# A change to a kernel

A Trainium2 kernel in raw Bass. Each change is traced through the code before it is run; then its result is given, and at the end why.

## The inputs

From the reference program:

~~~python
D_MODEL = 1024
BATCH = 1
SEQ = 128
DEPTH = 2
DEC_BATCH = 1
DEC_SEQ = 256
PAST_LEN = 128
GRID_W = 64
N_MIXERS = 2
N_LAYERS_A = (DEPTH + 1) // 2
N_LAYERS_B = DEPTH // 2
CONV_W = 5
CHUNK = 64
E_A = 2 * D_MODEL
H_A = 4
DH_A = E_A // H_A
QKV_BLOCK = 4
E_B = 2 * D_MODEL
P_B = 64
H_B = E_B // P_B
G_B = 4
HG_B = H_B // G_B
D_STATE = 128
MOE_GROUPS = 4
MOE_EXPERTS = 4
TOP_K_E = 2
D_FF_E = 256
ALPHA = (2.0 * DEPTH) ** 0.25
BETA = (8.0 * DEPTH) ** -0.25
EPS = 1e-5
kernel_name = 'hybrid_mlstm_ssd_hmoe_diffusion_step'
~~~

The reference program's inputs, by name, type and shape:

~~~text
x_prompt: float32 [1, 128, 1024]
x_sample: float32 [1, 256, 1024]
state_mlstm_C: float32 [1, 1, 2, 4, 512, 512]
state_mlstm_n: float32 [1, 1, 2, 4, 512]
state_mlstm_m: float32 [1, 1, 2, 4]
state_ssd: float32 [1, 1, 2, 32, 64, 128]
c: float32 [1, 1024]
c_ctx: float32 [1024]
ada_w: float32 [2, 1024, 6144]
ada_b: float32 [2, 6144]
ln_w: float32 [2, 2, 1024]
ln_b: float32 [2, 2, 1024]
a_w_in: float32 [1, 1024, 4096]
a_conv_w: float32 [1, 5, 2048]
a_conv_b: float32 [1, 2048]
a_w_q: float32 [1, 512, 4, 4]
a_w_k: float32 [1, 512, 4, 4]
a_w_v: float32 [1, 512, 4, 4]
a_w_gates: float32 [1, 6144, 16]
a_b_gates: float32 [1, 16]
a_norm_w: float32 [1, 2048]
a_skip: float32 [1, 2048]
a_w_down: float32 [1, 2048, 1024]
b_w_in: float32 [1, 1024, 5184]
b_conv_w: float32 [1, 5, 3072]
b_conv_b: float32 [1, 3072]
b_dt_bias: float32 [1, 2, 32]
b_a_log: float32 [1, 2, 32]
b_d_skip: float32 [1, 32]
b_norm_w: float32 [1, 2048]
b_w_out: float32 [1, 2048, 1024]
moe_w_rg: float32 [2, 1024, 4]
moe_b_rg: float32 [2, 4]
moe_w_re: float32 [2, 4, 1024, 4]
moe_b_re: float32 [2, 4, 4]
moe_w_gate: float32 [2, 4, 4, 1024, 256]
moe_w_up: float32 [2, 4, 4, 1024, 256]
moe_w_down: float32 [2, 4, 4, 256, 1024]
~~~

## The kernel

This version passes the check below. Parts that the changes do not touch are left out, as marked.

~~~python
from contextlib import ExitStack
import concourse.bass as bass
from concourse import mybir
F32 = mybir.dt.float32
BF16 = mybir.dt.bfloat16
F16 = mybir.dt.float16
U32 = mybir.dt.uint32
ALU = mybir.AluOpType
ACT = mybir.ActivationFunctionType
X = mybir.AxisListType.X
P = 128
TP, TS = 128, 256
T = TP + TS
NT = T // P
STREAMS = ((0, TP), (TP, T))
D = 1024
KD = D // P
E2 = 2048
KE = E2 // P
DEPTH = 2
ALPHA = (2.0 * DEPTH) ** 0.25
EPS = 1e-5
# ... lines 23 to 25 left out
H = 4
DH = E2 // H
KH = DH // P
G = 4
HG = 8
PH = 64
# ... lines 32 to 39 left out
NPAIR = NEXP // 2
OCH = 32
NOC = P // OCH
MAXO = 20
MAXOQ = MAXO // NOC
RING = 6
ARENA = 37120
SLAB = 1024
# ... lines 48 to 53 stand in the diff
        def sb(name, cols, parts=P):
            return ctx.enter_context(nc.sbuf_tensor(name, [parts, cols], F32))
        sems = {}
        def sem(name):
            if name not in sems:
                sems[name] = ctx.enter_context(nc.semaphore(name))
            return sems[name]
# ... lines 61 to 63 left out
        def v3(ap, n):
            return ap.rearrange("p (n c) -> p n c", n=n)
        def v4(ap, a, b):
            return ap.rearrange("p (a b c) -> p a b c", a=a, b=b)
# ... lines 68 to 74 left out
        ident = sb("ident", P)
        ones = sb("ones", P)
        ones_d = sb("ones_d", P)
        strip_f = sb("strip_f", 3 * P)
        strip_b = sb("strip_b", 3 * P)
        gates_w = sb("gates_w", (3 * KE + 1) * 16)
# ... lines 81 to 86 left out
        dt_bias = sb("dt_bias", 1, 64)
# ... lines 88 to 91 left out
        before = ctx.enter_context(nc.sbuf_tensor("before", [P, P], BF16))
        ones_b = ctx.enter_context(nc.sbuf_tensor("ones_b", [P, P], BF16))
        tok_no = ctx.enter_context(nc.sbuf_tensor("tok_no", [P, 4], F16))
        slots = ctx.enter_context(nc.sbuf_tensor("slots", [P, 2 * NT], U32))
# ... lines 96 to 101 stand in the diff
        c_wi = sm[:, 160:176].rearrange("p (t d h) -> p t d h", t=2, d=2)
        c_nM = sm[:, 176:200].rearrange("p (t d h) -> p t d h", t=NT, d=2)
        c_fl = sm[:, 200:224].rearrange("p (t d h) -> p t d h", t=NT, d=2)
# ... lines 105 to 116 left out
        at = [0]
        def region(cols, start=None):
            if start is not None:
                at[0] = start
            a = at[0]
            at[0] += cols
            assert at[0] <= ARENA, at[0]
            return arena[:, a:a + cols], a
        a_xc, _ = region(KE * T, 0)
        a_xc = v3(a_xc, KE)
        xu_r, xu_at = region(KE * W_PAD)
        a_xu = v3(xu_r, KE)
        q_r, _ = region(KE * T)
        a_qT = v3(q_r, KE)
        a_sz = v3(q_r, KE)
        k_r, _ = region(KE * T)
        a_kT = v3(k_r, KE)
        v_r, _ = region(NT * E2)
        a_v = v3(v_r, NT)
        scan_at = at[0]
        e_r, _ = region(2 * 2 * 5 * P)
        a_E = v4(e_r, 2, 2)
        a_pT, _ = region(5 * P)
# ... lines 140 to 146 left out
        blockmask, _ = region(P)
        ada_early, ada_late = v3(a_cst[:, 0, :], 2), v3(gates_w[:, 0:512], 2)
        ada_rows = lambda s: (ada_early if s < 24 else ada_late)[:, s % 2, :]
        nrow = e_r[0:32, 0:P]
# ... lines 151 to 155 left out
        a_nM = v3(region(2 * T)[0][0:H, :], 2)
        a_wi = v3(region(2 * T)[0][0:H, :], 2)
# ... lines 158 to 186 stand in the diff
        l_v = region(T)[0]
# ... lines 188 to 191 left out
        sel_r, _ = region(2 * NT * MAXO * OCH // 2)
        m_sel = sel_r[:, 0:NT * NEXP * CAP // 2].bitcast(BF16).rearrange("p (t s) -> p t s", t=NT)
        m_sel2 = sel_r.bitcast(BF16).rearrange("p (i t s) -> p i t s", i=2, t=NT)
        m_rows = sel_r[:, 0:T]
# ... lines 196 to 200 left out
        m_L = v3(region(NT * 20)[0], NT)
# ... lines 202 to 234 left out
        b_nw = lambda c: par[:, 2, 88 + c:89 + c]
# ... lines 236 to 240 left out
        def add(kind, w, c0, quarters=(0, 1)):
# ... lines 242 to 312 left out
        filled = sem("filled")
        n_filled = [0]
        group = {}
# ... lines 316 to 320 left out
        def read(stage):
            return sem(stage + "_read")
        def w_used(l):
            return sem(f"w_used_{l}")
        def claim(pe, stage, bank=None, evictions=1, freed_at=None):
            k = stage_n.get(stage, 0)
            stage_n[stage] = k + 1
            if bank is None:
                bank = next_bank[0] % ring_banks[0]
                next_bank[0] += 1
            if occupant[bank]:
                pe.wait_ge(*occupant[bank])
            occupant[bank] = freed_at or (read(stage), evictions * (k + 1))
            return (stage, k, bank), banks[bank]
        def finish(ins, key=None):
            n_filled[0] += 1
            ins.then_inc(filled, 1)
            if key:
                group[key[:2]] = (key[2], n_filled[0])
        def spend(ins, l, key=None):
# ... lines 341 to 344 left out
        def await_bank(eng, stage, k):
            b, n = group[stage, k]
            eng.wait_ge(filled, n)
            return banks[b]
# ... lines 349 to 353 left out
        mm = nc.tensor.matmul
        @block.tensor
        def _(pe):
# ... lines 357 to 391 left out
            def project(stage, kind, ready, with_ada=False):
                keys = [claim(pe, stage) for _ in range(2)]
                for half in (0, 1):
                    n, w = slab(kind)
                    w = v3(w, 4)
                    for j in (0, 1):
                        for k in range(4):
                            ready(4 * half + k)
                            last = mm(keys[j][1][:, 0:T], w[:, k, P * j:P * j + P], hT[:, 4 * half + k, :],
                                      start=half == 0 and k == 0, stop=half == 1 and k == 3, skip_group_check=True)
                        if half or j:
                            finish(last, keys[j][0] if half else None)
                    used(n)
                    if with_ada:
                        ada_slab()
# ... lines 407 to 423 left out
            def layer_norm(n):
# ... lines 425 to 430 left out
                for k in range(KD):
                    pe.wait_ge(sem("sq_ready"), KD * n + k + 1)
                    last = mm(ps[:, 0:T], ones_d[:, :], hT[:, k, :], start=k == 0, stop=k == KD - 1)
# ... lines 434 to 448 stand in the diff
                              start=False, stop=True)
# ... lines 450 to 605 left out
            for _ in range(8):
# ... lines 607 to 616 stand in the diff
# ... lines 617 to 628 left out
            for c in range(KE):
                pe.wait_ge(sem("bd_ready"), c + 1)
                pe.wait_ge(sem("xc_ready"), c + 1)
                for i, st in enumerate(("qT", "kT", "vT")):
# ... lines 633 to 637 left out
                    else:
                        for (t0, t1), o in zip(STREAMS, (PAD, TP + 3 * PAD)):
                            last = mm(ps[:, t0:t1], a_bd[:, c % 2, i].rearrange("p b c -> p (b c)"),
                                      a_xu[:, c, o:o + t1 - t0], start=True, stop=True)
                    finish(last, key)
# ... lines 643 to 649 stand in the diff
            def decays(h):
                for d in range(2):
                    key, ps = claim(pe, "abc")
                    finish(mm(ps[:, 0:T], ident[0:H, h:h + 1].to_broadcast([H, P]), a_a[:, d, :],
                              start=True, stop=True), key)
            def scores(h):
# ... lines 656 to 671 left out
# ... lines 672 to 678 stand in the diff
# ... lines 679 to 684 left out
            for h in range(H):
# ... lines 686 to 731 left out
                for d in range(2):
                    for j in range(KH):
                        last = mm(ps[:, KH * d + j:KH * d + j + 1], a_kw[:, d, P * j:P * j + P], ones[:, 0:1],
# ... lines 735 to 741 stand in the diff
            def head_back(c):
                key, ps = claim(pe, "hn")
                pe.wait_ge(sem("hn_ready"), NT * (c // KH + 1))
                for t in range(NT):
# ... lines 746 to 752 stand in the diff
# ... lines 753 to 760 left out
# ... lines 761 to 767 stand in the diff
# ... lines 768 to 806 left out
            def new_state(n):
                g, d = divmod(n, 2)
                pe.wait_ge(sem("wx_ready"), n + 1)
                key, ps = claim(pe, "sn", bank=7)
                for i in range(4):
                    last = mm(ps[:, P * i:P * i + P], b_wx[:, d, P * i:P * i + P], b_Bt[:, g, :],
                              start=True, stop=True)
                finish(last, key)
            z_at_work = {}
            def z_part(n):
# ... lines 817 to 823 stand in the diff
                n_slab_z, w = z_at_work[half]
                for k in range(2 * part, 2 * part + 2):
                    last = mm(ps[:, 0:T], v3(w, 4)[:, k % 4, P * (c % 2):P * (c % 2) + P], hT[:, k, :],
                              start=k == 0, stop=k == KD - 1, skip_group_check=True)
# ... lines 828 to 835 stand in the diff
                    for r in range(2):
# ... lines 837 to 898 stand in the diff
# ... lines 899 to 965 left out
        def _(pool):
            pl = nc.gpsimd
            n_link = [0]
            def link(ins):
                n_link[0] += 1
                ins.then_inc(sem("pool_step"), 1)
                pool.wait_ge(sem("pool_step"), n_link[0])
# ... lines 973 to 1082 left out
                        ).then_inc(sem(f"gathered{t}"), 16)
# ... lines 1084 to 1092 stand in the diff
                    pl.tensor_tensor(out=b_wx[:, d, :].rearrange("p (h c) -> p h c", h=HG),
# ... lines 1094 to 1099 stand in the diff
            ac = nc.scalar.activation
            n_link = [0]
            def link(ins):
                n_link[0] += 1
                ins.then_inc(sem("act_step"), 1)
                act.wait_ge(sem("act_step"), n_link[0])
# ... lines 1106 to 1136 left out
                last.then_inc(sem("h_ready"), 1)
# ... lines 1138 to 1149 left out
                act.wait_ge(sem("h_ready"), k + 1)
                ac(xT[:, k, :], xT[:, k, :], ACT.Copy, scale=ALPHA).then_inc(sem("x_scaled"), 1)
            act.wait_ge(sem("pads"), 1)
            def conv_silu(c, cbuf, bias, out, ready):
                act.wait_ge(sem("conv_ready"), c + 1)
                ac(out[:, 0:TP], cbuf[:, 0:TP], ACT.Silu, bias=bias)
                ac(out[:, TP:T], cbuf[:, TP + 2 * PAD:], ACT.Silu, bias=bias).then_inc(sem(ready), 1)
            def padded(dst, ps, stage):
                ac(dst[:, PAD:PAD + TP], ps[:, 0:TP], ACT.Copy)
                ac(dst[:, TP + 3 * PAD:T + 3 * PAD], ps[:, TP:T], ACT.Copy).then_inc(read(stage), 1)
# ... lines 1160 to 1166 stand in the diff
                    ada_row(8 + c)
            conv_silu(KE - 1, a_cbuf[:, (KE - 1) % 2, :], a_cb(KE - 1), a_xc[:, KE - 1, :], "xc_ready")
            for c in range(KE):
                ps = await_bank(act, "qT", c)
                ac(a_qT[:, c, :], ps[:, 0:T], ACT.Copy).then_inc(read("qT"), 1)
                ps = await_bank(act, "vT", c)
                if c >= 2:
                    act.wait_ge(filled, group["v", c - 2][1])
# ... lines 1175 to 1191 left out
                    ac(a_E[:, h % 2, d, :], a_E[:, h % 2, d, :], ACT.Exp).then_inc(sem("e_ready"), 1)
            weights_exp(0)
            for h in range(H):
# ... lines 1195 to 1208 left out
                for d in range(2):
                    for j in range(KH):
# ... lines 1211 to 1214 left out
                        ac(a_cst[:, n % 2, :], ps[:, :], ACT.Copy).then_inc(read("cn"), 1)
                        act.wait_ge(read("cn"), n + 1)
                        act.dma_start(o_["C"][0, 0, d, h, P * j:P * j + P, :],
# ... lines 1218 to 1231 stand in the diff
                ada_row(s)
            def layer_norm(n, l, i, after):
                for k in range(KD):
                    act.wait_ge(read("mean"), KD * n + k + 1)
                    ac(hT[:, k, :], xT[:, k, :], ACT.Square).then_inc(sem("sq_ready"), 1)
                ps = await_bank(act, "var", n)
                ac(l_rs, ps[:, 0:T], ACT.Sqrt, bias=eps[:, :]).then_inc(read("var"), 1)
# ... lines 1239 to 1246 left out
                        act.wait_ge(sem("h_ready"), KD * (n + 1) + k + 1)
# ... lines 1248 to 1320 left out
            def b_silu(c):
                out, w = (b_bc[:, c, :], 16 + c) if c < 8 else (b_xs[:, c - 8, :], c - 8)
                act.wait_ge(sem("conv_ready"), KE + c + 1)
                cb = b_cbuf[:, c % 2, :]
                ac(out[:, 0:TP], cb[:, 0:TP], ACT.Silu, bias=b_cbias(w))
                ac(out[:, TP:T], cb[:, TP + 2 * PAD:], ACT.Silu, bias=b_cbias(w)).then_inc(sem("xs_ready"), 1)
            for c in range(24):
# ... lines 1328 to 1331 left out
                if c:
# ... lines 1333 to 1338 stand in the diff
                ps = await_bank(act, "h0", c)
                ac(b_h0[:, c // 4, 512 * (c % 4):512 * (c % 4) + 512], ps[:, :], ACT.Copy).then_inc(read("h0"), 1)
            ps = await_bank(act, "Bt", 0)
            ac(b_Bt.rearrange("p g n -> p (g n)"), ps[:, :], ACT.Copy).then_inc(read("Bt"), 1)
            for c in range(KE):
                ps = await_bank(act, "xt", c)
                ac(b_x[:, :, P * c:P * c + P], v3(ps[:, 0:T], NT), ACT.Copy).then_inc(read("xt"), 1)
            def new_state(n):
                g, d = divmod(n, 2)
                ps = await_bank(act, "sn", n)
                if n >= 2:
                    act.wait_ge(sem(f"out{n % 2}"), 16 * (OUT_C + n // 2))
                ac(b_st[:, n % 2, :], ps[:, :], ACT.Copy).then_inc(read("sn"), 1)
# ... lines 1352 to 1389 stand in the diff
            layer_norm(3, 1, 1, None)
# ... lines 1391 to 1404 left out
        def _(dve):
# ... lines 1406 to 1412 left out
            def link(ins):
                step(ins)
                settle()
# ... lines 1416 to 1430 left out
            def conv(c, src, dst, w, ready):
                last = ve.tensor_scalar(dst, src[:, 0:W_PAD - 2 * PAD], w(0), None, ALU.mult)
                for j in range(1, TAPS):
                    link(last)
                    last = ve.scalar_tensor_tensor(out=dst, in0=src[:, j:j + W_PAD - 2 * PAD], scalar=w(j), in1=dst,
# ... lines 1436 to 1442 stand in the diff
            ada(1, 0, 16, 48)
            for c in range(KE):
                ps = await_bank(dve, "kT", c)
# ... lines 1446 to 1453 stand in the diff
                                 ALU.add).then_inc(read("grow"), 1)
# ... lines 1455 to 1475 left out
            for d in range(2):
                end = TP - 1 if d == 0 else 0
                step(ve.tensor_tensor(out=m_new[:, d:d + 1], in0=a_b[:, d, end:end + 1], in1=a_nM[:, d, end:end + 1],
# ... lines 1479 to 1490 stand in the diff
                s = (strip_f, strip_b)[d]
                return s[:, P:2 * P] if t == 0 else s[:, P:3 * P] if t == 1 else s[:, 0:2 * P]
            def weights(h):
                E = a_E[:, h % 2]
                if h >= 2:
                    dve.wait_ge(filled, group["pT", 2 * h - 3][1])
# ... lines 1497 to 1508 left out
                            dve.wait_ge(sem("e_ready"), 2 * h + d + 1)
# ... lines 1510 to 1540 left out
            for h in range(H):
# ... lines 1542 to 1567 left out
# ... lines 1568 to 1575 stand in the diff
                for t in range(NT):
                    n = NT * h + t
                    hh = a_h[:, t, DH * h:DH * h + DH]
# ... lines 1579 to 1581 left out
            for c in range(KE):
                ps = await_bank(dve, "hn", c)
                xc = a_xc[:, c, :]
# ... lines 1585 to 1591 stand in the diff
                for v, (t0, t1) in enumerate(STREAMS):
# ... lines 1593 to 1622 left out
            def first_max(src, mx, out, tmp):
# ... lines 1624 to 1627 left out
# ... lines 1628 to 1638 stand in the diff
# ... lines 1639 to 1755 left out
# ... lines 1756 to 1764 stand in the diff
# ... lines 1765 to 1781 left out
            for d in range(2):
                q = slice(32 * d, 32 * d + 32)
# ... lines 1784 to 1795 stand in the diff
# ... lines 1796 to 1803 left out
            ps = await_bank(dve, "bcol", 0)
            step(ve.tensor_scalar(b_col[:, 0:192], ps[:, 0:192], -1.0, None, ALU.mult))
            ve.tensor_copy(b_col[:, 192:384], ps[:, 192:384]).then_inc(read("bcol"), 1)
            ps = await_bank(dve, "bcol", 1)
            step(ve.tensor_copy(b_col[:, 512:576], ps[:, 0:64]))
# ... lines 1809 to 1834 stand in the diff
                    dve.wait_ge(sem("inter_ready"), 2 * g + i - 2)
                ps = await_bank(dve, "inter", 4 * g + i)
                c0 = 384 + 64 * (t - 1) + 32 * d + HG * g
                out = b_part if d else b_inter[:, g % 2, t - 1, :]
                ve.tensor_tensor(out=out.rearrange("p (h c) -> p h c", h=HG), in0=ps.rearrange("p (h c) -> p h c", h=HG),
                                 in1=bc(b_col[:, c0:c0 + HG], PH), op=ALU.mult).then_inc(read("inter"), 1)
                if d:
# ... lines 1842 to 1881 stand in the diff
                ps = await_bank(dve, "yB", m)
# ... lines 1883 to 1901 left out
    arrays, ins, outs = {}, {}, {}
    def rows(w):
        w = np.asarray(w).reshape(DEPTH, NEXP, -1, P, w.shape[-1])
        return w.transpose(0, 1, 3, 2, 4)
# ... lines 1906 to 1912 left out
        ins[name] = nc.dram_tensor("in_" + name, a.shape, mybir.dt.from_np(a.dtype), kind="ExternalInput").ap()
# ... lines 1914 to 1918 left out
~~~

## The check

Each version is built for the chip and then run in the instruction-level simulator with its race detector on. The run must end, and the outputs must be finite and agree with the reference within bounds. A version can fail by a data race, a semaphore race, a deadlock, NaN or inf, wrong values, a read of memory that it has not written, or a refusal by the build. The simulator fills memory that was never written with NaN and refuses most reads of bytes that still belong to an earlier tile.

## Change 1, to the kernel above

~~~diff
--- before.py
+++ after.py
@@ -48,6 +48,8 @@
 MSLAB = 2048
 MRING = 12
 MSLABS = 6 * NPAIR
+ZT = 8
+SQ_LAG = 14
 def program(nc, i_, o_):
     ctx = ExitStack()
     with ctx:
@@ -96,6 +98,7 @@
         tok_at = ctx.enter_context(nc.sbuf_tensor("tok_at", [P, NPAIR + MAXOQ + 1], U32))
         plan = ctx.enter_context(nc.sbuf_tensor("plan", [1, MAXO + 1], mybir.dt.int32))
         htok = nc.dram_tensor("htok", [T, D], F32, kind="Internal").ap()
+        acs_dram = nc.dram_tensor("acs_rows", [2, G * HG, T], F32, kind="Internal").ap()
         yg = nc.dram_tensor("yg", [NEXP * CAP + MAXO * OCH, D], F32, kind="Internal").ap()
         sm = sb("sm", 308)
         nT = sm[:, 128:160].rearrange("p (d h j) -> p d h j", d=2, h=H)
@@ -158,29 +161,34 @@
         a_fl = v3(region(2 * T)[0][0:H, :], 2)
         a_a = v3(gates_w[0:H, 0:2 * T], 2)
         a_grow = a_cbuf[0:96, 0, 0:T]
+        SEGMENTS = (((0, 0, P, 0), (1, P, 2 * P, TP), (2, 3 * P, P, 2 * P)),
+                    ((0, 0, P, 0), (1, P, P, TP), (2, 2 * P, 2 * P, TP)))
         prow = v3(region(5 * P, scan_at)[0], 5)
         x_tok = v3(region(NT * D, 0)[0], NT)
         b_xs = v3(region(KE * T, 0)[0], KE)
         b_bc = v3(region(2 * G * T)[0], 2 * G)
         bx_r, _ = region(NT * E2)
         b_x = v3(bx_r, NT)
-        b_sq = v3(bx_r, KE)
         _, y_at = region(NT * E2)
         b_h0 = v3(region(2 * E2)[0], 2)
-        z_r, z_at = region(KE * T)
-        b_z = v3(z_r, KE)
+        z_r, z_at = region(ZT * T)
+        b_z = v3(z_r, ZT)
+        b_row = region(3 * 2 * T)[0].rearrange("p (s u t) -> p s u t", s=3, u=2)
+        xdt_0, _ = region(2 * NT * P)
         b_acs = region(T)[0][0:64, :]
         b_col = region(9 * 64)[0]
         b_E = v4(region(4 * 512)[0], 2, 2)
-        b_cb = v3(region(2 * 5 * P)[0], 2)
+        b_cb = v4(region(2 * 2 * 512)[0], 2, 2)
         b_inter = region(2 * 2 * 512, y_at + 2 * P * KD)[0].rearrange("p (g t c) -> p g t c", g=2, t=2)
-        acs_parts = v3(gates_w[0:64, 0:3 * T // 2].bitcast(mybir.dt.bfloat16), 3)
-        ident_b = gates_w[0:64, 3 * T // 2:3 * T // 2 + 32].bitcast(mybir.dt.bfloat16)
+        b_sq = v3(gates_w[:, 0:2 * T], 2)
         b_pre = v3(region(4 * W_PAD, y_at)[0], 4)
         b_cbuf = v3(region(2 * (W_PAD - 2 * PAD))[0], 2)
         b_dt, b_u, b_l, b_eq, b_es = (region(T)[0][0:64, :] for _ in range(5))
         b_Bt = v3(region(G * P)[0], G)
         b_part = region(512)[0]
+        xdt_1, _ = region(2 * NT * P)
+        assert at[0] <= y_at + NT * E2
+        b_xdt = [v4(x, 2, NT) for x in (xdt_0, xdt_1)]
         b_wx = v3(region(2 * E2 // G, y_at)[0], 2)
         b_st = v3(region(2 * 512)[0], 2)
         b_t = v3(region(2 * 512, KE * T)[0], 2)
@@ -434,15 +442,15 @@
                 finish(last, key)
             def moe(l):
                 L = f"_{l}"
-                key, ps = claim(pe, "rows")
+                key, ps = claim(pe, "logits")
                 for k in range(KD):
                     pe.wait_ge(sem("h_ready"), 8 * (2 * l + 1) + k + 1)
                     o, j = (KD * l + k) * 20, k % 4
                     last = mm(ps[32 * j:32 * j + 32, 0:T], route_all[:, o:o + 32], hT[:, k, :],
                               start=k < 4, stop=k >= 4)
                 finish(last, key)
-                pe.wait_ge(read("rows"), l + 1)
-                key, ps = claim(pe, "route")
+                pe.wait_ge(read("logits"), 2 * l + 1)
+                key, ps = claim(pe, "logits")
                 for t in range(NT):
                     mm(ps[:, 20 * t:20 * t + 20], m_rows[:, P * t:P * t + P], pick[:, 0:20], start=True, stop=False)
                     last = mm(ps[:, 20 * t:20 * t + 20], ones[0:1, :], route_b[0:1, 20 * l:20 * l + 20],
@@ -607,10 +615,10 @@
                 ada_slab()
             ada_turn()
             for s in range(8):
-                project("xu", "xu", lambda k: pe.wait_ge(sem("h_ready"), k + 1) if s == 0 else None, True)
+                project("in", "xu", lambda k: pe.wait_ge(sem("h_ready"), k + 1) if s == 0 else None, True)
             ada_turn()
             ring_banks[0] = 6
-            gkey, gps = claim(pe, "gates", bank=6)
+            gkey, gps = claim(pe, "single", bank=6)
             def gates(c):
                 pe.wait_ge(read("qT"), c + 1)
                 pe.wait_ge(read("kT"), c + 1)
@@ -643,7 +651,7 @@
                 if c:
                     gates(c - 1)
             gates(KE - 1)
-            pe.wait_ge(read("gates"), 1)
+            pe.wait_ge(read("single"), 1)
             for kind in range(4):
                 key, ps = claim(pe, "grow")
                 finish(mm(ps[0:H, 0:T], pick[0:96, 4 * kind:4 * kind + 4], a_grow, start=True, stop=True), key)
@@ -672,7 +680,7 @@
                 finish(last, key)
             scores(0)
             pe.wait_ge(sem("rows_ready"), 1)
-            key, ps = claim(pe, "col")
+            key, ps = claim(pe, "single")
             for q, src in enumerate((a_nM, a_wi, a_fl)):
                 for t in range(NT):
                     for d in range(2):
@@ -735,7 +743,7 @@
                                   start=True, stop=True)
                 finish(last, key)
             pe.wait_ge(read("nn"), H)
-            key, ps = claim(pe, "nrow")
+            key, ps = claim(pe, "single")
             finish(nc.tensor.transpose(ps[0:32, 0:P], sm[:, 128:160], ident[:, :]), key)
             group["scan_done", 0] = n_filled[0]
             ring_banks[0] = 5
@@ -746,7 +754,7 @@
                     last = nc.tensor.transpose(ps[:, P * t:P * t + P], a_h[:, t, P * c:P * c + P], ident[:, :])
                 finish(last, key)
             for s in range(8):
-                project("z", "z", lambda k: None, True)
+                project("in", "z", lambda k: None, True)
                 if s:
                     head_back(2 * s - 2)
                     head_back(2 * s - 1)
@@ -761,7 +769,7 @@
             layer_norm(1)
             n, w = slab("dt")
             w = v3(w[:, 0:KD * 64], KD)
-            key, ps = claim(pe, "dt")
+            key, ps = claim(pe, "single")
             for k in range(KD):
                 pe.wait_ge(sem("h_ready"), 16 + k + 1)
                 last = mm(ps[0:64, 0:T], w[:, k, :], hT[:, k, :], start=k == 0, stop=k == KD - 1)
@@ -817,7 +825,7 @@
                 c, part = divmod(n, 4)
                 half = part // 2
                 if part == 0:
-                    z_at_work["key"] = claim(pe, "zb", bank=4)
+                    z_at_work["key"] = claim(pe, "in", bank=c % 2)
                 if c % 2 == 0 and part % 2 == 0:
                     z_at_work[half] = slab("zb")
                 key, ps = z_at_work["key"]
@@ -828,8 +836,8 @@
                 finish(last, key if part == 3 else None)
                 if c % 2 and part % 2:
                     used(n_slab_z)
-            def products(g, which, bank):
-                key, ps = claim(pe, "cb", bank=bank)
+            def products(g, which):
+                key, ps = claim(pe, "cb", bank=7, evictions=2)
                 if which == "cbP":
                     last = mm(ps[:, 0:TP], b_bc[:, g, 0:TP], b_bc[:, G + g, 0:TP], start=True, stop=True)
                 else:
@@ -837,62 +845,53 @@
                         last = mm(ps[:, TS * r:TS * r + TS], b_bc[:, g, TP + P * r:TP + P * r + P],
                                   b_bc[:, G + g, TP:T], start=True, stop=True)
                 finish(last, key)
-            def cached(g, i, bank):
+            def cached(g, i):
                 d, t = i // 2, i % 2 + 1
-                key, ps = claim(pe, "inter", bank=bank)
+                key, ps = claim(pe, "inter", bank=4 + i % 2)
                 finish(mm(ps[:, :], b_bc[:, G + g, P * t:P * t + P], b_h0[:, d, 512 * g:512 * g + 512],
                           start=True, stop=True), key)
-            def broadcast(n):
-                head, d = divmod(n, 2)
-                key, ps = claim(pe, "acsb", bank=n % 4)
-                row = 32 * d + head
-                for i in range(3):
-                    last = mm(ps[:, 0:T], ident_b[:, row:row + 1].to_broadcast([64, P]), acs_parts[:, i, :],
-                              start=i == 0, stop=i == 2)
-                finish(last, key)
-            products(0, "cbP", 7)
-            products(0, "cbS", 6)
+            def squares(c):
+                pe.wait_ge(sem("gsq_ready"), c + 1)
+                last = mm(msq_ps[:, 0:T], ones_d[:, :], b_sq[:, c % 2, :], start=c == 0, stop=c == KE - 1)
+                finish(last, msq_key if c == KE - 1 else None)
+                group["squared", c] = n_filled[0]
+            products(0, "cbP")
+            products(0, "cbS")
             for i in range(4):
-                cached(0, i, 4 + i % 2)
-            for n in range(3):
-                broadcast(n)
-            y_key = None
-            for n in range(2 * G * HG):
-                head, d = divmod(n, 2)
-                g, hh = divmod(head, HG)
-                if n + 3 < 2 * G * HG:
-                    broadcast(n + 3)
-                if n % 4 == 0:
-                    y_key, y_ps = claim(pe, "y", bank=5 + n // 4 % 2)
+                cached(0, i)
+            msq_key, msq_ps = claim(pe, "single", bank=6)
+            for m in range(2 * KE):
+                c, d = divmod(m, 2)
+                g, u = divmod(m, HG)
+                if d == 0:
+                    y_key, y_ps = claim(pe, "y", bank=2 + c % 2)
                     pe.wait_ge(sem("inter_ready"), 2 * g + 2)
                     for t in (1, 2):
-                        mm(y_ps[:, P * t:P * t + P], b_inter[:, g % 2, t - 1, PH * hh:PH * hh + P], ident[:, :],
+                        mm(y_ps[:, P * t:P * t + P], b_inter[:, g % 2, t - 1, P * (c % 4):P * (c % 4) + P], ident[:, :],
                            start=t == 1, stop=False, skip_group_check=True)
-                pe.wait_ge(sem("w_ready"), n + 1)
-                rows = slice(PH * (head % 2), PH * (head % 2) + PH)
+                z_part(2 * m)
+                pe.wait_ge(sem("xdt_ready"), m + 1)
+                pe.wait_ge(sem("w_ready"), m + 1)
                 for i, (q0, w, o, r) in enumerate((((0, P, 0, 0), (TP, 2 * P, P, 1), (TP + P, P, 3 * P, 2)),
                                                    ((0, P, 0, 0), (TP, P, P, 1), (TP, 2 * P, 2 * P, 2)))[d]):
-                    last = mm(y_ps[rows, q0:q0 + w], b_x[:, r, PH * head:PH * head + PH],
-                              b_E[:, hh % 2, d, o:o + w], start=False, stop=d == 1 and i != 1,
-                              skip_group_check=True)
-                finish(last, y_key if n % 4 == 3 else None)
-                group["w_used", n] = n_filled[0]
-                z_part(n)
-                u = n % (2 * HG)
+                    for h in range(2):
+                        last = mm(y_ps[PH * h:PH * h + PH, q0:q0 + w], b_xdt[c % 2][:, d, r, PH * h:PH * h + PH],
+                                  b_E[:, h, d, o:o + w], start=False, stop=d == 1 and i != 1,
+                                  skip_group_check=True)
+                finish(last, y_key if d else None)
+                group["w_used", m] = n_filled[0]
+                z_part(2 * m + 1)
                 if g + 1 < G:
-                    if u in (1, 3, 5, 7):
-                        cached(g + 1, u // 2, 7)
-                    elif u == 9:
-                        products(g + 1, "cbP", 7)
-                    elif u == 12:
-                        products(g + 1, "cbS", 7)
-                elif u % 2:
-                    new_state(u // 2)
-            key, ps = claim(pe, "msq")
-            for c in range(KE):
-                pe.wait_ge(sem("gsq_ready"), c + 1)
-                last = mm(ps[:, 0:T], ones_d[:, :], b_sq[:, c, :], start=c == 0, stop=c == KE - 1)
-            finish(last, key)
+                    if u < 4:
+                        cached(g + 1, u)
+                    elif u < 6:
+                        products(g + 1, ("cbP", "cbS")[u - 4])
+                else:
+                    new_state(u)
+                if m >= SQ_LAG and (m - SQ_LAG) % 2 == 0:
+                    squares((m - SQ_LAG) // 2)
+            for c in range((2 * KE - SQ_LAG + 1) // 2, KE):
+                squares(c)
             group["rms_done", 0] = n_filled[0]
             project_back("yB", "out", b_xs, lambda k: pe.wait_ge(sem("gB_ready"), k + 1))
             layer_norm(2)
@@ -1084,9 +1083,22 @@
             moe(0)
             pool.wait_ge(sem("h_ready"), 17)
             pl.memset(b_pre.rearrange("p k t -> p (k t)"), 0.0).then_inc(sem("pads"), 1)
+            def xdt(c):
+                pool.wait_ge(read("xt"), c + 1)
+                if c >= 2:
+                    pool.wait_ge(filled, group["y", c - 2][1])
+                for d in range(2):
+                    for h in range(2):
+                        o = 192 + 32 * d + 2 * c + h
+                        ins = pl.tensor_tensor(out=b_xdt[c % 2][:, d, :, PH * h:PH * h + PH],
+                                               in0=b_x[:, :, P * c + PH * h:P * c + PH * h + PH],
+                                               in1=b_col[:, o:o + 129:64].unsqueeze(2).to_broadcast([P, NT, PH]),
+                                               op=ALU.mult)
+                    ins.then_inc(sem("xdt_ready"), 1)
             pool.wait_ge(read("bcol"), 2)
+            for c in range(13):
+                xdt(c)
             for g in range(G):
-                pool.wait_ge(read("xt"), 4 * g + 4)
                 for d in range(2):
                     if g:
                         pool.wait_ge(filled, group["sn", 2 * (g - 1) + d][1])
@@ -1094,6 +1106,8 @@
                                      in0=b_x[:, 0, 512 * g:512 * g + 512].rearrange("p (h c) -> p h c", h=HG),
                                      in1=b_col[:, 512 + 32 * d + HG * g:512 + 32 * d + HG * g + HG]
                                      .unsqueeze(2).to_broadcast([P, HG, PH]), op=ALU.mult).then_inc(sem("wx_ready"), 1)
+                if g + 13 < KE:
+                    xdt(g + 13)
             moe(1)
         @block.scalar
         def _(act):
@@ -1160,7 +1174,7 @@
             for c in range(KE):
                 if c % 2 == 0:
                     ada_row(8 + c)
-                padded(a_xu[:, c, :], await_bank(act, "xu", c), "xu")
+                padded(a_xu[:, c, :], await_bank(act, "in", c), "in")
                 if c:
                     conv_silu(c - 1, a_cbuf[:, (c - 1) % 2, :], a_cb(c - 1), a_xc[:, c - 1, :], "xc_ready")
                 if c % 2:
@@ -1218,14 +1232,14 @@
                                       a_cst[:, n % 2, :]).then_inc(sem(f"out{n % 2}"), 16)
             act.wait_ge(sem("hvar_ready"), 1)
             ac(h_rs, h_rs, ACT.Sqrt).then_inc(sem("sqrt_ready"), 1)
-            act.wait_ge(read("nrow"), 1)
+            act.wait_ge(read("single"), 3)
             act.dma_start(o_["n"][0, 0].rearrange("d h (j p) -> (d h j) p", p=P), nrow[:, :]).then_inc(sem("out_mn"), 16)
             act.wait_ge(sem("out0"), 16 * OUT_C)
             for c in range(KE):
                 if c % 2 == 0:
                     ada_row(24 + c)
-                ps = await_bank(act, "z", c)
-                ac(a_sz[:, c, :], ps[:, 0:T], ACT.Silu).then_inc(read("z"), 1)
+                ps = await_bank(act, "in", KE + c)
+                ac(a_sz[:, c, :], ps[:, 0:T], ACT.Silu).then_inc(read("in"), 1)
                 if c % 2:
                     ada_row(24 + c)
             for s in range(40, 48):
@@ -1333,6 +1347,7 @@
                     b_silu(c - 1)
             b_silu(23)
             act.wait_ge(sem("acs_ready"), 1)
+            act.dma_start(acs_dram.rearrange("d h t -> (d h) t"), b_acs).then_inc(sem("acs_out"), 16)
             ac(b_u[:, 0:TP], b_acs[:, 0:TP], ACT.Exp, bias=acs_end, scale=-1.0).then_inc(sem("row_exps"), 1)
             ac(b_es[:, TP:T], b_acs[:, TP:T], ACT.Exp).then_inc(sem("row_exps"), 1)
             for c in range(8):
@@ -1352,38 +1367,61 @@
                 act.wait_ge(read("sn"), n + 1)
                 act.dma_start(o_["s"][0, 0, d, HG * g:HG * g + HG].rearrange("(k j) p n -> (j p) k n", j=2),
                               v3(b_st[:, n % 2, :], 4)).then_inc(sem(f"out{n % 2}"), 16)
-            def products(g, which):
-                if g >= 2:
-                    act.wait_ge(sem("w_ready"), 2 * HG * (g - 1))
-                ps = await_bank(act, "cb", 2 * g + (which == "cbS"))
-                if which == "cbP":
-                    ac(b_cb[:, g % 2, 0:P], ps[:, 0:P], ACT.Copy).then_inc(read("cb"), 1)
-                else:
-                    ac(b_cb[:, g % 2, P:5 * P], ps[:, :], ACT.Copy).then_inc(read("cb"), 1)
+            def rows(m):
+                c, d = divmod(m, 2)
+                act.dma_start(b_row[:, m % 3], acs_dram[d:d + 1, 2 * c:2 * c + 2, :].to_broadcast([P, 2, T])).then_inc(
+                    sem(f"row_in{m % 3}"), 16)
+            def decays(m):
+                c, d = divmod(m, 2)
+                act.wait_ge(sem(f"row_in{m % 3}"), 16 * (m // 3 + 1))
+                if m >= 2:
+                    act.wait_ge(filled, group["w_used", m - 2])
+                for h in range(2):
+                    for t, o, w, s0 in SEGMENTS[d]:
+                        at = 64 * t + 32 * d + 2 * c + h
+                        ins = ac(b_E[:, h, d, o:o + w], b_row[:, m % 3, h, s0:s0 + w], ACT.Exp, bias=b_col[:, at:at + 1])
+                ins.then_inc(sem("e_ready"), 1)
             def z_tile(c):
-                ps = await_bank(act, "zb", c)
-                ac(b_z[:, c, :], ps[:, 0:T], ACT.Silu).then_inc(read("zb"), 1)
-            products(0, "cbP")
-            products(0, "cbS")
-            for n in range(2 * G * HG):
-                act.wait_ge(read("acsb"), n + 1)
-                e = b_E[:, n // 2 % 2, n % 2, :]
-                ac(e, e, ACT.Exp).then_inc(sem("e_ready"), 1)
-                g, u = divmod(n, 2 * HG)
-                if g + 1 < G and u in (12, 15):
-                    products(g + 1, "cbP" if u == 12 else "cbS")
-                if n % 4 == 1 and n > 4:
-                    z_tile(n // 4 - 1)
-                if g == G - 1 and u >= 4 and u % 2 == 0:
-                    new_state(u // 2 - 2)
+                ps = await_bank(act, "in", 2 * KE + c)
+                if c >= ZT:
+                    act.wait_ge(sem("g_ready"), c - ZT + 1)
+                func = ACT.Silu if c == KE - 1 else ACT.Copy
+                ac(b_z[:, c % ZT, :], ps[:, 0:T], func).then_inc(read("in"), 1)
+            def z_silu(c0, c1):
+                act.wait_ge(read("in"), 2 * KE + c1)
+                zs = b_z[:, c0 % ZT:c0 % ZT + c1 - c0, :]
+                ac(zs, zs, ACT.Silu).then_inc(sem("z_silu"), 1)
+            def normed(c):
+                act.wait_ge(sem("g_ready"), c + 1)
+                if c >= 2:
+                    act.wait_ge(filled, group["squared", c - 2])
+                ac(b_sq[:, c % 2, :], b_xs[:, c, :], ACT.Square).then_inc(sem("gsq_ready"), 1)
+                ac(b_xs[:, c, :], b_xs[:, c, :], ACT.Copy, scale=b_nw(c)).then_inc(sem("gB_ready"), 1)
+            act.wait_ge(sem("acs_out"), 16)
+            rows(0)
+            rows(1)
+            act.wait_ge(read("bcol"), 2)
+            for m in range(2 * KE):
+                decays(m)
+                if m + 2 < 2 * KE:
+                    if m:
+                        act.wait_ge(sem("e_ready"), 2 * H + m)
+                    rows(m + 2)
+                if m % 2 and m >= 3:
+                    z_tile((m - 3) // 2)
+                if m in (9, 17, 25):
+                    z_silu((m - 9) // 2, (m - 1) // 2)
+                if m >= 12 and m % 2 == 0:
+                    normed((m - 12) // 2)
+                if m >= 26:
+                    new_state(m - 26)
+            z_silu(12, 15)
+            z_tile(KE - 1)
             new_state(6)
-            z_tile(KE - 1)
             new_state(7)
-            for c in range(KE):
-                act.wait_ge(sem("g_ready"), c + 1)
-                ac(b_sq[:, c, :], b_xs[:, c, :], ACT.Square).then_inc(sem("gsq_ready"), 1)
-                ac(b_xs[:, c, :], b_xs[:, c, :], ACT.Copy, scale=b_nw(c)).then_inc(sem("gB_ready"), 1)
-            act.wait_ge(read("msq"), 1)
+            for c in range(10, KE):
+                normed(c)
+            act.wait_ge(read("single"), 5)
             ac(l_rs, l_v, ACT.Sqrt).then_inc(sem("sqrt_ready"), 1)
             layer_norm(2, 1, 0, (1, 24, False))
             moe(1)
@@ -1436,7 +1474,7 @@
                                                    op0=ALU.mult, op1=ALU.add)
                 last.then_inc(sem(ready), 1)
             for c in range(KE):
-                dve.wait_ge(read("xu"), c + 1)
+                dve.wait_ge(read("in"), c + 1)
                 if c >= 2:
                     dve.wait_ge(sem("xc_ready"), c - 1)
                 conv(c, a_xu[:, c, :], a_cbuf[:, c % 2, :], lambda j: a_cw(j, c), "conv_ready")
@@ -1446,8 +1484,8 @@
                 ve.tensor_copy(a_kT[:, c, :], ps[:, 0:T]).then_inc(read("kT"), 1)
                 ps = await_bank(dve, "v", c)
                 ve.tensor_copy(a_v[:, :, P * c:P * c + P], v3(ps[:, 0:T], NT)).then_inc(read("v"), 1)
-            ps = await_bank(dve, "gates", 0)
-            ve.tensor_copy(a_grow, ps[0:96, 0:T]).then_inc(read("gates"), 1)
+            ps = await_bank(dve, "single", 0)
+            ve.tensor_copy(a_grow, ps[0:96, 0:T]).then_inc(read("single"), 1)
             for kind in range(4):
                 ps = await_bank(dve, "grow", kind)
                 ve.tensor_scalar(a_rowG[:, kind, :], ps[0:H, 0:T], b_gates[:, kind:kind + 1], None,
@@ -1479,12 +1517,12 @@
                                       op=ALU.add))
             link(ve.scalar_tensor_tensor(out=a_fl, in0=a_nM, scalar=-1.0, in1=a_b, op0=ALU.mult, op1=ALU.subtract))
             ve.tensor_scalar(a_nM, a_nM, -1.0, None, ALU.mult).then_inc(sem("gate_m"), 1)
-            ps = await_bank(dve, "col", 0)
+            ps = await_bank(dve, "single", 1)
             link(ve.tensor_scalar(c_wi.rearrange("p t d h -> p (t d h)"), ps[:, 32:48], DH ** -0.5, None, ALU.mult))
             step(ve.tensor_copy(c_nM.rearrange("p t d h -> p (t d h)"), ps[:, 0:24]))
             step(ve.tensor_copy(c_wk, ps[:, 72:80]))
-            ve.tensor_copy(c_fl.rearrange("p t d h -> p (t d h)"), ps[:, 48:72]).then_inc(read("col"), 1)
-            dve.wait_ge(read("col"), 1)
+            ve.tensor_copy(c_fl.rearrange("p t d h -> p (t d h)"), ps[:, 48:72]).then_inc(read("single"), 1)
+            dve.wait_ge(read("single"), 2)
             settle()
             TILES = ((0, 0, P), (1, P, TS), (2, P + TS, TS))
             def strip(d, t):
@@ -1568,8 +1606,8 @@
                 ps = await_bank(dve, "nn", h)
                 ve.tensor_copy(nT[:, :, h, :], ps[:, 0:8].rearrange("p (d j) -> p d j", d=2)).then_inc(read("nn"), 1)
             ve.tensor_scalar(h_rs, h_mv[:, :, 1], EPS, None, ALU.add).then_inc(sem("hvar_ready"), 1)
-            ps = await_bank(dve, "nrow", 0)
-            ve.tensor_copy(nrow[:, :], ps[0:32, 0:P]).then_inc(read("nrow"), 1)
+            ps = await_bank(dve, "single", 2)
+            ve.tensor_copy(nrow[:, :], ps[0:32, 0:P]).then_inc(read("single"), 1)
             dve.wait_ge(sem("sqrt_ready"), 1)
             link(ve.reciprocal(h_rs, h_rs))
             for h in range(H):
@@ -1585,7 +1623,7 @@
                 ve.scalar_tensor_tensor(out=xc, in0=ps[:, 0:T], scalar=a_nw(c), in1=xc, op0=ALU.mult,
                                         op1=ALU.add).then_inc(read("hn"), 1)
                 dve.wait_ge(read("hn"), c + 1)
-                dve.wait_ge(read("z"), c + 1)
+                dve.wait_ge(read("in"), KE + c + 1)
                 ve.tensor_tensor(out=xc, in0=xc, in1=a_sz[:, c, :], op=ALU.mult).then_inc(sem("gA_ready"), 1)
             def residual(n, l, gate, m, src, done, permuted=False):
                 dve.wait_ge(sem("x_scaled"), KD * n + m + 1)
@@ -1628,11 +1666,11 @@
                 link(ve.tensor_tensor(out=out, in0=tmp, in1=bc(r_mp, 4), op=ALU.is_equal))
             def moe(l):
                 L = f"_{l}"
-                ps = await_bank(dve, "rows", l)
-                ve.tensor_copy(m_rows, ps[:, 0:T]).then_inc(read("rows"), 1)
-                ps = await_bank(dve, "route", l)
-                ve.tensor_copy(m_L.rearrange("p t c -> p (t c)"), ps[:, 0:60]).then_inc(read("route"), 1)
-                dve.wait_ge(read("route"), l + 1)
+                ps = await_bank(dve, "logits", 2 * l)
+                ve.tensor_copy(m_rows, ps[:, 0:T]).then_inc(read("logits"), 1)
+                ps = await_bank(dve, "logits", 2 * l + 1)
+                ve.tensor_copy(m_L.rearrange("p t c -> p (t c)"), ps[:, 0:60]).then_inc(read("logits"), 1)
+                dve.wait_ge(read("logits"), 2 * l + 2)
                 lg, le = m_L[:, :, 0:4], m_L[:, :, 4:20].rearrange("p t (g e) -> p t g e", g=NG)
                 first_max(lg, r_mx, r_ohg, r_t4)
                 ve.tensor_tensor(out=r_eg, in0=lg, in1=bc(r_mx, 4), op=ALU.subtract).then_inc(sem("route_a"), 1)
@@ -1756,9 +1794,9 @@
             layer_norm(0, 0, 0, (0, 24, False))
             moe(0)
             layer_norm(1, 0, 1, (1, 0, True))
-            ps = await_bank(dve, "dt", 0)
-            ve.tensor_scalar(b_dt, ps[0:64, 0:T], dt_bias[:, :], None, ALU.add).then_inc(read("dt"), 1)
-            dve.wait_ge(read("dt"), 1)
+            ps = await_bank(dve, "single", 3)
+            ve.tensor_scalar(b_dt, ps[0:64, 0:T], dt_bias[:, :], None, ALU.add).then_inc(read("single"), 1)
+            dve.wait_ge(read("single"), 4)
             ve.scalar_tensor_tensor(out=b_u, in0=b_dt, scalar=-1.0, in1=b_dt, op0=ALU.mult,
                                     op1=ALU.min).then_inc(sem("softplus_x"), 1)
             dve.wait_ge(sem("softplus_ln"), 2)
@@ -1784,12 +1822,6 @@
                 end = TP - 1 if d == 0 else 0
                 ins = ve.tensor_copy(acs_end[q, :], b_acs[q, end:end + 1])
             ins.then_inc(sem("acs_ready"), 1)
-            link(ve.tensor_copy(ident_b, ident[0:64, 0:64]))
-            link(ve.tensor_copy(b_l, b_acs))
-            for i in range(3):
-                link(ve.tensor_copy(acs_parts[:, i, :], b_l))
-                if i < 2:
-                    link(ve.tensor_tensor(out=b_l, in0=b_l, in1=acs_parts[:, i, :], op=ALU.subtract))
             def rows_done():
                 dve.wait_ge(sem("row_exps"), 2)
                 ve.tensor_tensor(out=b_es[:, 0:TP], in0=b_u[:, 0:TP], in1=b_dt[:, 0:TP],
@@ -1809,26 +1841,17 @@
             ve.tensor_copy(b_col[:, 384:512], ps[:, 64:192]).then_inc(read("bcol"), 1)
             dve.wait_ge(read("bcol"), 2)
             settle()
-            nacs = lambda t, r: b_col[:, 64 * t + r:64 * t + r + 1]
-            dtc = lambda t, r: b_col[:, 192 + 64 * t + r:193 + 64 * t + r]
-            def segments(g, d):
-                cb = b_cb[:, g % 2, :]
-                if d == 0:
-                    return ((0, 0, P, 0, strip_b[:, P:2 * P], cb[:, 0:P]),
-                            (1, P, 2 * P, TP, strip_b[:, P:3 * P], cb[:, P:3 * P]),
-                            (2, 3 * P, P, 2 * P, strip_b[:, P:2 * P], cb[:, 4 * P:5 * P]))
-                return ((0, 0, P, 0, strip_f[:, P:2 * P], cb[:, 0:P]),
-                        (1, P, P, TP, strip_f[:, P:2 * P], cb[:, P:2 * P]),
-                        (2, 2 * P, 2 * P, TP, strip_f[:, 0:2 * P], cb[:, 3 * P:5 * P]))
-            def args(n):
-                head, d = divmod(n, 2)
-                if n >= 4:
-                    dve.wait_ge(filled, group["w_used", n - 4])
-                ps = await_bank(dve, "acsb", n)
-                for t, o, w, s0, mask, _ in segments(0, d):
-                    ins = ve.scalar_tensor_tensor(out=b_E[:, head % 2, d, o:o + w], in0=ps[:, s0:s0 + w],
-                                                  scalar=nacs(t, 32 * d + head), in1=mask, op0=ALU.add, op1=ALU.min)
-                ins.then_inc(read("acsb"), 1)
+            strips = ((strip_b[:, P:2 * P], strip_b[:, P:3 * P], strip_b[:, P:2 * P]),
+                      (strip_f[:, P:2 * P], strip_f[:, P:2 * P], strip_f[:, 0:2 * P]))
+            def masked(g, which):
+                ps = await_bank(dve, "cb", 2 * g + which)
+                for d in range(2):
+                    for i, (t, o, w, s0) in enumerate(SEGMENTS[d]):
+                        if (t > 0) == which:
+                            q0 = s0 if t == 0 else s0 - TP + TS * (t - 1)
+                            ins = ve.scalar_tensor_tensor(out=b_cb[:, g % 2, d, o:o + w], in0=strips[d][i], scalar=-1.0,
+                                                          in1=ps[:, q0:q0 + w], op0=ALU.is_ge, op1=ALU.mult)
+                    ins.then_inc(read("cb"), 1)
             def cached(g, i):
                 d, t = i // 2, i % 2 + 1
                 if d and (g or i > 2):
@@ -1842,40 +1865,49 @@
                     dve.wait_ge(read("inter"), 4 * g + i + 1)
                     both = b_inter[:, g % 2, t - 1, :]
                     ve.tensor_tensor(out=both, in0=both, in1=b_part, op=ALU.add).then_inc(sem("inter_ready"), 1)
-            def gated(c):
+            def skipped(c):
                 ps = await_bank(dve, "y", c)
                 xs = b_xs[:, c, :]
                 ve.scalar_tensor_tensor(out=xs, in0=xs, scalar=d_skip[:, c:c + 1], in1=ps[:, 0:T], op0=ALU.mult,
                                         op1=ALU.add).then_inc(read("y"), 1)
+            def gated(c):
+                if c < KE - 1:
+                    dve.wait_ge(sem("z_silu"), min(c // 4, 3) + 1)
+                else:
+                    dve.wait_ge(read("in"), 3 * KE)
                 dve.wait_ge(read("y"), c + 1)
-                dve.wait_ge(read("zb"), c + 1)
-                ve.tensor_tensor(out=xs, in0=xs, in1=b_z[:, c, :], op=ALU.mult).then_inc(sem("g_ready"), 1)
+                xs = b_xs[:, c, :]
+                ve.tensor_tensor(out=xs, in0=xs, in1=b_z[:, c % ZT, :], op=ALU.mult).then_inc(sem("g_ready"), 1)
+            masked(0, 0)
+            masked(0, 1)
             for i in range(4):
                 cached(0, i)
-            args(0)
-            args(1)
-            for n in range(2 * G * HG):
-                if n + 2 < 2 * G * HG:
-                    args(n + 2)
-                head, d = divmod(n, 2)
-                g, u = divmod(n, 2 * HG)
+            for m in range(2 * KE):
+                c, d = divmod(m, 2)
+                g, u = divmod(m, HG)
                 if u == 0:
-                    dve.wait_ge(read("cb"), 2 * g + 2)
-                dve.wait_ge(sem("e_ready"), 2 * H + n + 1)
-                for t, o, w, _, _, cbs in segments(g, d):
-                    e = b_E[:, head % 2, d, o:o + w]
-                    ins = ve.scalar_tensor_tensor(out=e, in0=e, scalar=dtc(t, 32 * d + head), in1=cbs, op0=ALU.mult,
-                                                  op1=ALU.mult)
-                ins.then_inc(sem("w_ready"), 1)
-                if g + 1 < G and u in (3, 5, 7, 9):
-                    cached(g + 1, (u - 3) // 2)
-                if n % 4 == 2 and n > 4:
-                    gated(n // 4 - 1)
-            gated(KE - 1)
+                    dve.wait_ge(read("cb"), 4 * g + 4)
+                dve.wait_ge(sem("e_ready"), 2 * H + m + 1)
+                e = b_E[:, :, d, :]
+                ve.scalar_tensor_tensor(out=e, in0=e, scalar=1.0, in1=b_cb[:, g % 2, d, :].unsqueeze(1).to_broadcast([P, 2, 512]),
+                                        op0=ALU.min, op1=ALU.mult).then_inc(sem("w_ready"), 1)
+                if g + 1 < G:
+                    if 1 <= u < 5:
+                        cached(g + 1, u - 1)
+                    elif u >= 6:
+                        masked(g + 1, u - 6)
+                if m % 2 and m >= 3:
+                    skipped((m - 3) // 2)
+                if 10 <= m < 14 or 18 <= m < 22 or 26 <= m < 30:
+                    gated((m - 10) // 8 * 4 + (m - 10) % 8)
+            skipped(KE - 2)
+            skipped(KE - 1)
+            for c in range(12, KE):
+                gated(c)
             for s in range(2):
                 dve.wait_ge(sem(f"out{s}"), 16 * (OUT_C + OUT_S))
-            ps = await_bank(dve, "msq", 0)
-            ve.tensor_scalar(l_v, ps[:, 0:T], float(D) / E2, EPS, ALU.mult, ALU.add).then_inc(read("msq"), 1)
+            ps = await_bank(dve, "single", 4)
+            ve.tensor_scalar(l_v, ps[:, 0:T], float(D) / E2, EPS, ALU.mult, ALU.add).then_inc(read("single"), 1)
             dve.wait_ge(sem("sqrt_ready"), 2)
             link(ve.reciprocal(l_rs, l_rs))
             for m in range(KD):
~~~

### Trace

1. Hunks in order.
- Constants ZT=8, SQ_LAG=14; new DRAM `acs_dram`.
- Arena: `b_z` shrinks to 8 tiles, `b_row`, `xdt_0` and `xdt_1` are added, `b_cb` becomes [2,2,512], `b_sq` moves to `gates_w`; `acs_parts` and `ident_b` go.
- PE: stages renamed to "logits", "in" and "single"; z banks 0 and 1, cb and sn bank 7, inter banks 4 and 5, y banks 2 and 3, mean-square bank 6; loop over 32 values of m instead of 64 of n.
- Pool: `xdt` added around `b_wx`.
- ACT: `rows`, `decays`, `z_tile`, `z_silu`, `normed` replace products, exp and the old z loop.
- DVE: `masked`, `skipped`, `gated` replace args and the old weights; the three-part split of `b_acs` goes.

2. Space. `b_xs` 0–6144, `b_bc` to 9216, `b_x` to 15360, y area to 21504, `b_h0` to 25600, `b_z` 3072 to 28672, `b_row` 2304 to 30976, `xdt_0` 768 to 31744, `b_acs` to 32128, `b_col` to 32704, `b_E` to 34752, `b_cb` 2048 to 36800. The assert `at[0] <= ARENA` allows 37120, so 320 columns (1280 bytes per partition) remain. With PAD 2, `W_PAD` is 392; the chain from `y_at` gives `b_pre` to 16928, `b_cbuf` to 17696, five rows to 19616, `b_Bt` to 20128, `b_part` to 20640 and `xdt_1` to 21408, below 21504. `gates_w` has 784 columns and `b_sq` needs 768.

3. Renamed counters. "single" is claimed for gates, col, nrow, dt, msq: k=0..4. DVE awaits 0,1,2,3,4; waits are for 1, 2, 3, 4 and 5. "logits" gives 2l and 2l+1, with waits 2l+1 and 2l+2. "in" counts 16 for xu, 16 for z and 16 for zb; `read("in")` is incremented only by ACT, in order. Waits `c + 1`, `KE + c + 1` and `3 * KE` agree. Whether an omitted line still names an old stage cannot be seen.

4. Bank 7. "cb" has `evictions=2`, and `masked` increments once per d, so tile k is free at 2(k+1). Could the PE stall at u=5? Its claim for cbS needs `masked(g+1, 0)`, which DVE reaches at u=6. DVE needs `decays(8g+6)`, which waits `w_used` 8g+4, already finished by the PE. No cycle. The sn claim waits for cb at 16, then sn in turn.

5. Mask indices. d=0, t=2: s0=256, q0=256-128+256=384, width 128, the old `cb[:, 4P:5P]`. d=1, t=2: q0=256, width 256, the old 3P:5P. `(t > 0) == which` works with integers 0 and 1. The strip values are left out; the old code used them with `min`, and the new `is_ge` against -1 assumes 0 or above for allowed and below -1 for masked.
Unmasked exponents can be positive, possibly inf in `b_E`; `op0=ALU.min` with 1.0 then bounds them before the multiply by 0. The range of the inputs is not printed.

6. Row DMA. `rows(m + 2)` writes slot (m+2)%3=(m-1)%3, read by `decays(m-1)`; `act.wait_ge(sem("e_ready"), 2 * H + m)` closes that. `acs_out` at 16 precedes the first read. Each slot has its own semaphore, the guard the Trainium skill asks for under "DMA: Bandwidth & Descriptors", where in-flight transfers sharing one can mislead a wait. `decays(m)` overwrites `b_E[:, :, d]` after `w_used` m-2.

7. Pool. `xdt(c)` waits `xt` c+1 and, for c≥2, y group c-2. At c=12 that is y 10, PE m=21. `b_wx` for g=1 waits sn 0 and 1 (PE m=24 and 25), then `xdt(14)` is needed at m=28. For g=2, sn 2 and 3 (m=26 and 27) come before `xdt(15)`, needed at m=30. No cycle. The slice `o:o+129:64` gives three columns and ends at most at 384.

8. z tiles. ACT `z_tile((m-3)//2)` runs 0 at m=3, 7 at m=17, 14 at m=31, then `z_tile(KE - 1)` once. `z_silu(0,4)` at m=9 follows tile 3; `z_silu(12,15)` follows tile 14. Slot reuse: tile 8 at m=19 waits `g_ready` 1, set by `gated(0)` at DVE m=10. Closed.

9. Squares and normed. PE squares run c=0 at m=14 to c=8 at m=30, then range(9,16). `normed(c)` runs 0..9 in the loop, then 10..15, waiting squared c-2. Each tile is visited once.

10. DVE `skipped`. The loop has `if m % 2 and m >= 3:` and `skipped((m - 3) // 2)`. Values: m=3 gives 0, m=5 gives 1, m=17 gives 7, m=29 gives 13, m=31 gives 14. After the loop stand `skipped(KE - 2)` and `skipped(KE - 1)`, that is 14 and 15. Is tile 14 processed twice? m=31 lies in `range(2 * KE)` and is odd, so yes.

11. Consequence of the repeat. The first call computes xs = xs·d_skip + y in place on `b_xs[:, 14, :]`. No gated call falls at m=31, and neither `cached` nor `masked` runs for g=3, so the next DVE operation is the second `skipped(14)`. Its only wait is `await_bank(dve, "y", c)`, which waits on `filled`, already satisfied by the PE. It reads the `xs` just being written, with no wait on the first call's `read("y")` increment. Under "VectorE: DVE Perf Modes" the Trainium skill states that the DRAIN after each DVE op does not make a same-engine read-after-write safe, while a semaphore does. `gated` has exactly such a wait, `dve.wait_ge(read("y"), c + 1)`; `skipped` has none.

12. Further effects. `read("y")` reaches 15 after the first call, so bank 2 counts as free under `occupant` before the second call has read it. The count becomes 17 in all, so `gated(15)`'s wait for 16 is met by the second `skipped(14)` rather than by `skipped(15)`. If the operations nevertheless ran in order, channel tile 14 would hold (xs·d+y)·d+y, which is finite and wrong.

13. Remaining DVE order. `gated` runs 0..3 at m=10..13, 4..7 at m=18..21, 8..11 at m=26..29, then 12..15; each after its tile's `z_silu`. The `b_inter` rewrite for g+1 waits the PE's `cached`, issued after the previous group's reads. These close.

14. Weighing. The doubled `skipped(14)` is certain on every schedule. It is first an unordered read-after-write on `b_xs[:, 14, :]`, which a race detector meets during the run, before the output comparison could show wrong values. A possible inf in `b_E` is less certain. The forecast is a data race, with wrong values as the alternative.

Verdict before the run: it fails with a data race (chance of passing: 4 in 100).

### Result

The version produced NaN or inf.

~~~text
NonfiniteError: dt.float32@arena_set+28672:[[37120, 128], [1, 128]]_acted has 6532 nonfinite elements, 39.8681640625%
~~~

## Trying a fix

The message counts 6532 nonfinite results, 39.87 percent of 128 by 128, of an activation on arena column 28672. That column starts `b_row` slot 0, so it is the first segment, h=0, of `decays(m)` with m a multiple of 3. The changed line takes `ACT.Exp` of `b_row` plus the negated column before any mask; 8128 entries lie on one side of the diagonal, and there the difference is positive and overflows. The old `args` applied `op1=ALU.min` first; the new min with 1.0 follows the Exp. A repair can bound the argument at 0. ScalarE can do it: Relu of column minus row, then Exp with scale -1, with a wait between, keeping the DVE order. `skipped(KE - 2)` repeats tile 14, as steps 10 to 12 hold; it goes too.

~~~diff
--- before.py
+++ after.py
@@ -1380,6 +1380,9 @@
                     for t, o, w, s0 in SEGMENTS[d]:
                         at = 64 * t + 32 * d + 2 * c + h
-                        ins = ac(b_E[:, h, d, o:o + w], b_row[:, m % 3, h, s0:s0 + w], ACT.Exp, bias=b_col[:, at:at + 1])
-                ins.then_inc(sem("e_ready"), 1)
+                        ins = ac(b_E[:, h, d, o:o + w], b_row[:, m % 3, h, s0:s0 + w], ACT.Relu,
+                                 bias=b_col[:, at:at + 1], scale=-1.0)
+                link(ins)
+                e = b_E[:, :, d, :]
+                ac(e, e, ACT.Exp, scale=-1.0).then_inc(sem("e_ready"), 1)
             def z_tile(c):
                 ps = await_bank(act, "in", 2 * KE + c)
@@ -1835,5 +1838,5 @@
             rows_done()
             ps = await_bank(dve, "bcol", 0)
-            step(ve.tensor_scalar(b_col[:, 0:192], ps[:, 0:192], -1.0, None, ALU.mult))
+            step(ve.tensor_copy(b_col[:, 0:192], ps[:, 0:192]))
             ve.tensor_copy(b_col[:, 192:384], ps[:, 192:384]).then_inc(read("bcol"), 1)
             ps = await_bank(dve, "bcol", 1)
@@ -1901,5 +1904,4 @@
                 if 10 <= m < 14 or 18 <= m < 22 or 26 <= m < 30:
                     gated((m - 10) // 8 * 4 + (m - 10) % 8)
-            skipped(KE - 2)
             skipped(KE - 1)
             for c in range(12, KE):
~~~

Relu leaves at least 0, so the Exp stays in 0 to 1; allowed entries keep their value if the running sums never rise along a direction, as the old bound suggests. `link` orders Exp after the six Relu writes, and `e_ready` still follows the last read of `b_row`. The y count ends at 16. Risks: a left-out reader of the negated columns of `b_col`, and a race or a wrong mask value that the early stop hid. Chance of passing: 73 in 100.

The patched version passed the check.

The run confirms that the inf is gone and no other fault shows; the patched version was not run on a chip. The Relu bound cures it. Given up: the one-pass Exp from `b_row`, now seven activations with a wait between; the later minimum with 1.0 is redundant. No run tested the removal of `skipped(KE - 2)` alone. "there the difference is positive and overflows" is too strong: 6532 of the 8128 masked entries overflowed.

## Why change 1 failed

The deciding rule is the check's: it lists "NaN or inf" as a failure, and the message shows that this is tested on the result of an instruction, not only on the outputs. In the kernel before the change, `args` applied `op0=ALU.add, op1=ALU.min` with the strip before Exp.

By the code, a chip would probably take the minimum with 1.0 and multiply by a zero mask, so the inf would likely not survive: on that reading only the checker objects to it. This is not run.

The trace in hindsight. Step 5 reached the place: "possibly inf in `b_E`; `op0=ALU.min` with 1.0 then bounds them". It assumed a later bound suffices, although the check lists "NaN or inf" apart from its demand that the outputs be finite. The input range is not printed, but the removed `args` lines made the lost protection visible.

Step 14 then ranked by certainty without comparing times: this Exp is at an m divisible by 3, so at m=30 at the latest, the doubled `skipped(14)` only at m=31 and after the loop.

That second fault, in steps 10 and 11, is read correctly from the code. The failing run reported inf first, so its race is not run. The patched version drops `skipped(KE - 2)` and does not have it.

Step 2 miscounts: `b_cbuf` takes 2 × 388 = 776 columns and ends at 17704, so `xdt_1` ends at 21416, still below 21504. Step 13 is loose on tile 15: `gated(15)` waits for `read("in")`, not for `z_silu`, because `z_tile(KE - 1)` applies Silu itself; the order still holds.

To carry over. When a mask moves from before an Exp to after it, check whether the masked-out exponents can overflow, and compare this with whether the check inspects intermediate results. Rank it by when that first Exp runs.
